# A change to a kernel

A Trainium2 kernel in Tile. Each change is traced through the code before it is run; then its result is given, and at the end why.

## The inputs

From the reference program:

~~~python
D_MODEL = 1024
BATCH = 1
SEQ = 512
DEPTH = 2
DEC_BATCH = 1
DEC_SEQ = 512
PAST_LEN = 128
PLE_DIM = 256
GRID_W = 64
N_BRANCH = 4
BRANCH_W = D_MODEL // 2
RET_HEADS = 4
RET_QK = BRANCH_W // (2 * RET_HEADS)
RET_V = BRANCH_W // RET_HEADS
RET_CHUNK = 128
ROPE_BASE = 10000.0
NAT_HEADS = 8
NAT_HD = BRANCH_W // NAT_HEADS
NAT_WIN_ROWS = 8
NAT_WIN_COLS = 16
LRU_BLOCKS = 8
LRU_BW = BRANCH_W // LRU_BLOCKS
LRU_CONV = 4
LRU_C = 8.0
HGRN_HEADS = 4
HGRN_DK = BRANCH_W // HGRN_HEADS
HGRN_DV = BRANCH_W // HGRN_HEADS
HGRN_CHUNK = 32
EPS = 1e-6
IN_SPLIT_SIZES = (
    RET_HEADS * RET_QK, RET_HEADS * RET_QK, RET_HEADS * RET_V, BRANCH_W,
    BRANCH_W, BRANCH_W, BRANCH_W, BRANCH_W,
    BRANCH_W, BRANCH_W,
    HGRN_HEADS * HGRN_DK, HGRN_HEADS * HGRN_DK, HGRN_HEADS * HGRN_DK,
    HGRN_HEADS * HGRN_DV, BRANCH_W,
)
W_IN = sum(IN_SPLIT_SIZES)
IN_SPLIT_POINTS = tuple(int(c) for c in np.cumsum(IN_SPLIT_SIZES)[:-1])
F32 = jnp.float32
~~~

The reference program's inputs, by name, type and shape:

~~~text
x_prompt: float32 [1, 512, 1024]
x_sample: float32 [1, 512, 1024]
p_prompt: float32 [2, 1, 512, 256]
p_sample: float32 [2, 1, 512, 256]
norm_mix: float32 [2, 1024]
w_in: float32 [2, 1024, 7168]
ret_decay_logit: float32 [2, 2, 4]
nat_rpb: float32 [2, 8, 15, 31]
lru_conv_w: float32 [2, 4, 512]
lru_conv_b: float32 [2, 512]
lru_wa: float32 [2, 2, 8, 64, 64]
lru_ba: float32 [2, 2, 512]
lru_wx: float32 [2, 2, 8, 64, 64]
lru_bx: float32 [2, 2, 512]
lru_lambda: float32 [2, 2, 512]
hgrn_lb_logits: float32 [2, 2, 512]
hgrn_norm: float32 [2, 512]
w_branch: float32 [2, 4, 512, 1024]
w_merge: float32 [2, 4, 1024, 1024]
w_out: float32 [2, 1024, 1024]
ple_norm: float32 [2, 1024]
w_ple_gate: float32 [2, 1024, 1024]
w_ple_proj: float32 [2, 256, 1024]
final_norm: float32 [1024]
~~~

## The kernel

This version passes the check below. Parts that the changes do not touch are left out, as marked.

~~~python
import itertools
from contextlib import ExitStack
import numpy as np
import concourse.bass as bass
import concourse.tile as tile
from concourse import bacc, mybir
from concourse.bass_utils import run_bass_kernel_spmd
F32 = mybir.dt.float32
F32R = mybir.dt.float32r
U8 = mybir.dt.uint8
AF = mybir.ActivationFunctionType
ALU = mybir.AluOpType
AX = mybir.AxisListType
PSUM = bass.MemoryType.PSUM
DRAM = bass.MemoryType.DRAM
P = 128
T = 512
DM = 1024
KD = 8
DEPTH = 2
EPS = 1e-6
END = object()
SPLIT = np.cumsum([0, 256, 256, 512, 512, 512, 512, 512, 512, 512, 512, 512, 512, 512, 512, 512])
(C_RQ, C_RK, C_RV, C_RG, C_NQ, C_NK, C_NV, C_NG, C_LX, C_LG, C_HQ, C_HFF, C_HFB, C_HI, C_HG) = [
    int(c) for c in SPLIT[:-1]]
# ... lines 26 to 59 left out
UNITS = unit_list()
UIDX = {u: i for i, u in enumerate(UNITS)}
NU = len(UNITS)
VOFF = {}
_n = 0
for _l in range(DEPTH):
    for _name, _w in (("mix", 8), ("ple", 8), ("gain", 4), ("cw", 16), ("cb", 4), ("ba", 8), ("bx", 8)):
        VOFF[(_name, _l)] = _n
        _n += _w
VOFF["fin"] = _n
_n += 8
VOFF["sp"] = _n
_n += 32
VOFF["lb"] = _n
_n += 16
NVEC = _n
class Trunk:
    def __init__(self, ctx, tc, io, order, dbg=None):
        self.tc = tc
        self.nc = tc.nc
        self.io = io
        self.order = order
        self.dbg = dbg or {}
        self.sb = ctx.enter_context(tc.tile_pool(name="sb", bufs=1))
        self.ps = ctx.enter_context(tc.tile_pool(name="ps", bufs=1, space=PSUM))
        self.dr = ctx.enter_context(tc.tile_pool(name="dr", bufs=1, space=DRAM))
    def s2(self, name):
        return self.sb.tile([P, T], F32, tag="s2", name=name, bufs=9)
    def k4(self, name, dt=F32):
        return self.sb.tile([P, 2, T], dt, tag="k4", name=name, bufs=16)
    def flat(self, name, w):
        return self.k4(name)[:].rearrange("p a t -> p (a t)")[:, 0:w]
    def b8(self, name, dt=F32):
        return self.sb.tile([P, 4, T], dt, tag="b8", name=name, bufs=5)
    def m2(self, name):
        return self.sb.tile([P, T], F32, tag="m2", name=name, bufs=8)
    def tiny(self, name, w=4):
        return self.sb.tile([P, w], F32, tag=f"tiny{w}", name=name, bufs=6)
    def mm(self, name):
        return self.ps.tile([P, T], F32, tag="mm", name=name, bufs=4)
    def co(self, name):
        return self.ps.tile([P, T], F32, tag="co", name=name, bufs=4)
    @staticmethod
    def view(t, off, dims):
        ap = t[:] if not isinstance(t, bass.AP) else t
        return bass.AP(ap.tensor, ap.offset + off, [list(ap.ap[0])] + [list(d) for d in dims])
    def setup(self):
        nc, sb, io = self.nc, self.sb, self.io
        def const(name, shape, src):
            t = sb.tile(shape, F32, tag=name, name=name)
            nc.sync.dma_start(out=t, in_=src)
            return t
        self.vec = const("vec", [P, NVEC], io["vec"])
        self.ident = const("ident", [P, P], io["ident"])
        self.cmask = const("cmask", [P, 3, 32], io["cmask"])
        lv = self.flat("lvf", 5 * P).rearrange("p (a t) -> p a t", t=P)
        nc.sync.dma_start(out=lv, in_=io["lvl"])
        self.lvl = sb.tile([P, 5, P], U8, tag="lvl", name="lvl")
        nc.gpsimd.tensor_copy(self.lvl, lv)
        self.ones = sb.tile([P, 1], F32, tag="ones", name="ones")
        nc.vector.memset(self.ones, 1.0)
        self.mhalf = sb.tile([P, 4], F32, tag="mhalf", name="mhalf")
        nc.vector.memset(self.mhalf, -0.5)
        V = nc.vector
        vec = self.vec
        def keep(name, w):
            return sb.tile([P, w], F32, tag=name, name=name)
        x = vec[:, VOFF["sp"]:VOFF["sp"] + 32]
        sp = self.sp = keep("spv", 32)
        ax, u, s, q = keep("sp_a", 32), keep("sp_u", 32), keep("sp_s", 32), keep("sp_q", 32)
        V.tensor_scalar(out=ax, in0=x, scalar1=-1.0, scalar2=None, op0=ALU.mult)
        V.tensor_tensor(out=ax, in0=ax, in1=x, op=ALU.max)
        nc.scalar.activation(u, ax, AF.Exp, scale=-1.0)
        V.tensor_scalar_add(s, u, 2.0)
        V.reciprocal(s, s)
        V.tensor_mul(s, s, u)
        V.tensor_mul(u, s, s)
        V.tensor_scalar(out=q, in0=u, scalar1=2.0 / 17.0, scalar2=None, op0=ALU.mult)
        for n in range(7, 0, -1):
            V.scalar_tensor_tensor(out=q, in0=q, scalar=2.0 / (2 * n + 1), in1=u, op0=ALU.add, op1=ALU.mult)
        V.scalar_tensor_tensor(out=q, in0=q, scalar=2.0, in1=s, op0=ALU.add, op1=ALU.mult)
        V.tensor_scalar(out=sp, in0=x, scalar1=-1.0, scalar2=0.0, op0=ALU.mult, op1=ALU.max)
        V.tensor_add(sp, sp, q)
        self.cA = keep("cA", 16)
        V.tensor_scalar(out=self.cA, in0=sp[:, 0:16], scalar1=-4.0, scalar2=None, op0=ALU.mult)
        self.lgam = keep("lgam", 16)
        V.tensor_scalar(out=self.lgam, in0=sp[:, 16:32], scalar1=-1.0, scalar2=None, op0=ALU.mult)
        lo = VOFF["lb"]
        a0, a1 = vec[:, lo:lo + 8], vec[:, lo + 8:lo + 16]
        mx, e0, e1, rs, lb = keep("lb_m", 8), keep("lb_e0", 8), keep("lb_e1", 8), keep("lb_r", 8), keep("lb_v", 16)
        V.tensor_tensor(out=mx, in0=a0, in1=a1, op=ALU.max)
        V.tensor_sub(e0, a0, mx)
        V.tensor_sub(e1, a1, mx)
        nc.scalar.activation(e0, e0, AF.Exp)
        nc.scalar.activation(e1, e1, AF.Exp)
        V.tensor_add(rs, e0, e1)
        V.reciprocal(rs, rs)
# ... lines 157 to 162 left out
        V.tensor_scalar(out=self.fa, in0=lb, scalar1=-0.5, scalar2=0.5, op0=ALU.mult, op1=ALU.add)
        V.tensor_scalar(out=self.fb, in0=lb, scalar1=0.5, scalar2=0.5, op0=ALU.mult, op1=ALU.add)
        V.tensor_scalar(out=self.ka, in0=self.fa, scalar1=0.5, scalar2=None, op0=ALU.mult)
        V.tensor_scalar(out=self.nka, in0=self.fa, scalar1=-0.5, scalar2=None, op0=ALU.mult)
# ... lines 167 to 171 left out
        self.hh = sb.tile([P, KD, T], F32R, tag="hh", name="hh")
        self.hl = sb.tile([P, KD, T], F32R, tag="hl", name="hl")
        self.R = [sb.tile([P, 4], F32, tag=f"R{g}", name=f"R{g}") for g in range(2)]
        self.bd = sb.tile([P, 16, 64], F32, tag="bd", name="bd")
    def vcol(self, name, l, i):
        o = (VOFF[name] if l is None else VOFF[(name, l)]) + i
        return self.vec[:, o:o + 1]
    def split(self, src, hi, lo, scale=1.0):
        nc = self.nc
        nc.scalar.activation(hi, src, AF.Copy, scale=scale)
        if scale == 1.0:
            nc.vector.tensor_sub(lo, src, hi.bitcast(F32))
        else:
            nc.vector.scalar_tensor_tensor(out=lo, in0=src, scalar=scale, in1=hi.bitcast(F32), op0=ALU.mult,
                                           op1=ALU.subtract)
    def weights(self, l, unit):
        nc, sb = self.nc, self.sb
        i = UIDX[unit]
        raw = sb.tile([P, DM], F32, tag="wr", name=f"wr{i}", bufs=3)
        nc.sync.dma_start(out=raw, in_=self.io["wu"][l, i])
        hi = sb.tile([P, DM], F32R, tag="wh", name=f"wh{i}", bufs=2)
        lo = sb.tile([P, DM], F32R, tag="wl", name=f"wl{i}", bufs=2)
        self.split(raw, hi[:], lo[:])
        return hi, lo
    def mm3(self, out, wh, wl, xh, xl, start, stop):
        t = self.nc.tensor
        t.matmul(out, lhsT=wh, rhs=xh, start=start, stop=False)
        t.matmul(out, lhsT=wh, rhs=xl, start=False, stop=False)
        t.matmul(out, lhsT=wl, rhs=xh, start=False, stop=stop)
    def ztile(self, l, unit, xh=None, xl=None, bank=None):
        wh, wl = self.weights(l, unit)
        ps = (bank or self.mm)("z")
# ... lines 204 to 210 left out
    def vproj(self, l, base, out):
        ps = [self.mm(f"v{c}") for c in range(4)]
        for q in range(4):
            wh, wl = self.weights(l, ("v", base, q))
            for kk in range(2):
                k = 2 * q + kk
                w = slice(512 * kk, 512 * kk + 512)
                for c in range(4):
                    t = slice(128 * c, 128 * c + 128)
                    self.mm3(ps[c], self.hh[:, k, t], self.hl[:, k, t], wh[:, w], wl[:, w], k == 0, k == KD - 1)
                if k < KD - 1:
                    yield
        V = self.b8("V")
        for c in range(4):
            self.nc.scalar.activation(V[:, c], ps[c], AF.Copy)
        out["V"] = V
        yield
    def rcol(self, sq, n, r):
        nc = self.nc
        c1 = self.co("ss")
        for c in range(4):
            nc.tensor.matmul(c1[:, c:c + 1], lhsT=sq[:, 128 * c:128 * c + 128], rhs=self.ones, start=True, stop=True)
        ms = self.tiny("ms")
        nc.vector.tensor_scalar(out=ms, in0=c1[:, 0:4], scalar1=1.0 / n, scalar2=EPS, op0=ALU.mult, op1=ALU.add)
        nc.gpsimd.tensor_tensor(out=r, in0=ms, in1=self.mhalf, op=ALU.pow)
    def rrow(self, r):
        c2 = self.co("rr")
        for c in range(4):
            self.nc.tensor.matmul(c2[:, 128 * c:128 * c + 128], lhsT=r[:, c:c + 1].to_broadcast([P, P]),
                                  rhs=self.ident, start=True, stop=True)
        return c2
    def rinv(self, sq, n):
        r = self.tiny("rt")
        self.rcol(sq, n, r)
        return self.rrow(r)
    def sumsq(self, acc, x, first, eng=None):
        nc = self.nc
        if first:
            nc.scalar.activation(acc, x, AF.Square)
        else:
            s = self.s2("sq")
            nc.scalar.activation(s, x, AF.Square)
            (eng or nc.gpsimd).tensor_tensor(out=acc, in0=acc, in1=s, op=ALU.add)
    def whole(self, gen):
        try:
            while True:
                next(gen)
        except StopIteration as e:
            return e.value
    def silu2(self, l, unit, name):
        nc = self.nc
        ps = self.whole(self.ztile(l, unit, bank=self.co))
        th = self.s2("th")
        nc.scalar.activation(th, ps, AF.Tanh, scale=0.5)
        g = self.s2(name)
        nc.vector.scalar_tensor_tensor(out=g, in0=th, scalar=1.0, in1=ps, op0=ALU.add, op1=ALU.mult)
        return g
    def finish_head(self, o, gate, gain, name, out):
        nc = self.nc
        sq = self.s2("osq")
        nc.scalar.activation(sq, o, AF.Square)
        t = self.s2("ot")
        if gain is None:
            nc.vector.tensor_mul(t, o, gate)
        else:
            nc.vector.scalar_tensor_tensor(out=t, in0=o, scalar=gain, in1=gate, op0=ALU.mult, op1=ALU.mult)
        yield
        r = self.tiny("rt")
        self.rcol(sq, 128, r)
        yield
        nc.vector.tensor_mul(t, t, self.rrow(r))
        out.append(self.out_pair(t, name))
        yield
    def out_pair(self, t, name):
        b = self.k4("bo" + name, F32R)
        self.split(t, b[:, 0], b[:, 1], 0.5)
        return b
    def x_src(self, g, l, m):
        return self.io["xT"][g, m] if l == 0 else self.x1[g][m]
    def norm_input(self, g, eng=None):
        acc = self.s2("acc")
        for m in range(8):
            x = self.s2("xin")
            self.nc.sync.dma_start(out=x, in_=self.io["xT"][g, m])
            self.sumsq(acc, x, m == 0, eng)
            yield
        self.rcol(acc, DM, self.R[g])
        yield
    def make_h(self, g, l):
        nc = self.nc
        r = self.rrow(self.R[g])
        for k in range(KD):
            x = self.s2("xh")
            nc.sync.dma_start(out=x, in_=self.x_src(g, l, k))
            nc.vector.scalar_tensor_tensor(out=x, in0=x, scalar=self.vcol("mix", l, k), in1=r, op0=ALU.mult,
                                           op1=ALU.mult)
            self.split(x, self.hh[:, k], self.hl[:, k])
            yield
    def d_proj(self, l, n, out):
        nc = self.nc
        q = self.silu2(l, ("z", C_HQ + 128 * n), "q2")
        yield
        f = self.k4("f")
        K = self.k4("K")
        for i, base in ((1, C_HFF), (0, C_HFB)):
            z = yield from self.ztile(l, ("z", base + 128 * n))
            th = self.s2("th")
            nc.scalar.activation(th, z, AF.Tanh, scale=0.5)
            c = 8 * l + 4 * (1 - i) + n
# ... lines 320 to 323 left out
            if i == 0:
                Q = self.k4("Q")
# ... lines 326 to 331 left out
    def hat(self, t, m, b0, size):
        return self.view(t, b0, [[2 * m, size // (2 * m)], [T + m, 2], [1, m]])
    def d_hat(self, K, m):
        kc = self.s2("kc")
        self.nc.scalar.activation(self.view(kc, 0, [[2 * m, T // (2 * m)], [m, 2], [1, m]]), self.hat(K, m, 0, T),
                                  AF.Copy)
        return kc
    def d_low(self, bank, col, kf, qf):
        for b in range(16):
            r0 = 32 * (b % 4)
            self.nc.tensor.matmul(bank[r0:r0 + 32, col + 32 * (b // 4):col + 32 * (b // 4) + 32], lhsT=kf(32 * b),
                                  rhs=qf(32 * b), start=True, stop=True, tile_position=(0, r0))
    def d_core(self, l, n, st, V, out):
        Q, f, K, q, ks, kc = st[n]
        nc = self.nc
        view = self.view
        AT = self.b8("AT")
        ac = self.sb.tile([P, P], F32, tag="ac", name="ac", bufs=2)
        bank = self.co("by")
        self.d_low(bank, 0, lambda o: ks[:, o:o + 32], lambda o: q[:, o:o + 32])
        m = 1
        while m <= 256:
            if m == 8:
                bank = self.co("bx")
            if m <= 16:
                self.d_low(bank, {1: 128, 2: 256, 4: 384, 8: 0, 16: 128}[m], lambda o: kc[:, o:o + 32],
                           lambda o: self.hat(Q, m, o, 32))
            elif m == 32:
                for b in range(8):
                    r0 = 64 * (b % 2)
                    c0 = 256 + 64 * (b // 2)
                    nc.tensor.matmul(bank[r0:r0 + 64, c0:c0 + 64], lhsT=kc[:, 64 * b:64 * b + 64],
                                     rhs=self.hat(Q, m, 64 * b, 64), start=True, stop=True, tile_position=(0, r0))
            elif m == 64:
                c64 = self.co("c64")
                for c in range(4):
                    nc.tensor.matmul(c64[:, 128 * c:128 * c + 128], lhsT=kc[:, 128 * c:128 * c + 128],
                                     rhs=self.hat(Q, m, 128 * c, 128), start=True, stop=True)
            elif m == 128:
                c128 = self.co("c128")
                for c in range(4):
                    d = c % 2
                    o = c ^ 1
                    nc.tensor.matmul(c128[:, 128 * c:128 * c + 128], lhsT=K[:, d, 128 * c:128 * c + 128],
                                     rhs=Q[:, 1 - d, 128 * o:128 * o + 128], start=True, stop=True)
            else:
                c256 = [self.co("c256") for _ in range(2)]
                for half in range(2):
                    for i in range(2):
                        c = 2 * half + i
                        nc.tensor.matmul(c256[half][:, 256 * i:256 * i + 256],
                                         lhsT=K[:, half, 128 * c:128 * c + 128],
                                         rhs=Q[:, 1 - half, 256 * (1 - half):256 * (1 - half) + 256], start=True,
                                         stop=True)
            if m < 256:
                n2 = T // (2 * m)
                full = [[T + m, 2], [2 * m, n2], [1, m]]
                qv, kv = view(Q, 0, full), view(K, 0, full)
                tq = view(f, 1, [[T - 1, 2], [2, n2], [0, m]])
                tk = view(f, T + 1, [[-(T + 1), 2], [2, n2], [0, m]])
                nc.gpsimd.tensor_tensor(out=kv, in0=kv, in1=tk, op=ALU.mult)
                nc.vector.tensor_tensor(out=qv, in0=qv, in1=tq, op=ALU.mult)
                if m < 64:
                    kc = self.d_hat(K, 2 * m)
                if m < 128:
                    nc.vector.tensor_tensor(out=f[:, :, 0:n2], in0=view(f, 0, [[T, 2], [2, n2]]),
                                            in1=view(f, 1, [[T, 2], [2, n2]]), op=ALU.mult)
            if m == 4:
                nc.scalar.activation(ac, bank[:, 0:128], AF.Copy)
                for i in range(3):
                    nc.vector.copy_predicated(ac, self.lvl[:, i], bank[:, 128 * i + 128:128 * i + 256])
            elif m == 32:
                for i in range(2):
                    nc.vector.copy_predicated(ac, self.lvl[:, 3 + i], bank[:, 128 * i:128 * i + 128])
                for r in range(2):
                    p = slice(64 * r, 64 * r + 64)
                    nc.scalar.activation(view(AT[p], 64 * r, [[T + 128, 4], [1, 64]]),
                                         bank[p, 256:512].rearrange("p (c t) -> p c t", t=64), AF.Copy)
                for r in range(4):
                    p = slice(32 * r, 32 * r + 32)
                    nc.scalar.activation(view(AT[p], 32 * r, [[T + 128, 4], [1, 32]]),
                                         ac[p].rearrange("p (c t) -> p c t", t=32), AF.Copy)
            elif m == 64:
                for r in range(2):
                    p = slice(64 * r, 64 * r + 64)
                    nc.scalar.activation(view(AT[p], 64 - 64 * r, [[T + 128, 4], [1, 64]]),
                                         view(c64[p], 64 - 64 * r, [[128, 4], [1, 64]]), AF.Copy)
            elif m == 128:
                nc.scalar.activation(view(AT, 128, [[2 * T + 256, 2], [T - 128, 2], [1, 128]]),
                                     c128[:].rearrange("p (a b t) -> p a b t", b=2, t=128), AF.Copy)
            elif m == 256:
                for half in range(2):
                    nc.scalar.activation(AT[:, 2 * half:2 * half + 2, 256 * (1 - half):256 * (1 - half) + 256],
                                         c256[half][:].rearrange("p (a t) -> p a t", t=256), AF.Copy)
            m *= 2
            yield
        gate = self.silu2(l, ("z", C_HG + 128 * n), "G")
        yield
        o = self.co("do")
        for c in range(4):
            nc.tensor.matmul(o, lhsT=V[:, c, 128 * n:128 * n + 128], rhs=AT[:, c], start=c == 0, stop=c == 3)
        yield from self.finish_head(o, gate, self.vcol("gain", l, n), f"d{n}", out)
    def a_proj(self, l, out):
        nc = self.nc
        yield from self.vproj(l, C_RV, out)
        cs = self.k4("cs")
        nc.sync.dma_start(out=cs[:, 0], in_=self.io["cos"])
        nc.sync.dma_start(out=cs[:, 1], in_=self.io["sin"])
        for nm, base, scale in (("q", C_RQ, 1.0), ("k", C_RK, 0.125)):
            raw = self.k4("raw")
            for i in range(2):
                z = yield from self.ztile(l, ("z", base + 128 * i))
                nc.scalar.activation(raw[:, i], z, AF.Copy, scale=scale)
                if i == 0:
                    yield
            sw = self.k4("sw")
            for b in range(4):
                nc.sync.dma_start(out=sw[32 * b:32 * b + 32], in_=raw[32 * (b ^ 1):32 * (b ^ 1) + 32])
            for i in range(2):
                nc.vector.tensor_mul(raw[:, i], raw[:, i], cs[:, 0])
                nc.gpsimd.tensor_mul(sw[:, i], sw[:, i], cs[:, 1])
                nc.vector.tensor_add(raw[:, i], raw[:, i], sw[:, i])
            out[nm] = raw
            yield
    def a_core(self, l, st, out):
        V, q, k = st["V"], st["q"], st["k"]
        for n in range(4):
            yield from self.a_head(l, n, V, q, k, out)
    def a_head(self, l, n, V, q, k, out):
        nc = self.nc
        dist = self.flat("dist", 896)
        nc.sync.dma_start(out=dist, in_=self.io["dist"])
        band = self.flat("band", 896)
        c0, c1 = 8 * l + n, 8 * l + 4 + n
        nc.vector.tensor_scalar(out=band, in0=dist, scalar1=self.lgam[:, c0:c0 + 1], scalar2=None, op0=ALU.mult)
        nc.vector.scalar_tensor_tensor(out=band, in0=dist, scalar=self.sp[:, 16 + c1:17 + c1], in1=band,
                                       op0=ALU.mult, op1=ALU.min)
        nc.scalar.activation(band, band, AF.Exp)
        nc.gpsimd.tensor_add(band[:, 384:512], band[:, 384:512], self.ident)
        yield
        S = self.b8("S")
        p0 = 64 * (n % 2)
        kt, qt = k[p0:p0 + 64, n // 2], q[p0:p0 + 64, n // 2]
        for c in range(4):
            ps = self.co("as")
            nc.tensor.matmul(ps, lhsT=kt[:, 128 * c:128 * c + 128], rhs=qt, start=True, stop=True)
            nc.vector.tensor_mul(S[:, c], ps, band[:, 384 - 128 * c:896 - 128 * c])
            if c == 1:
                yield
        gate = self.silu2(l, ("z", C_RG + 128 * n), "G")
        yield
        o = self.co("ao")
        for c in range(4):
            nc.tensor.matmul(o, lhsT=V[:, c, 128 * n:128 * n + 128], rhs=S[:, c], start=c == 0, stop=c == 3)
        yield from self.finish_head(o, gate, None, f"a{n}", out)
    def b_proj(self, l, out):
        nc = self.nc
        yield from self.vproj(l, C_NV, out)
        V = out["V"]
        vs = self.dr.tile([8, 64, T], F32, tag="vs", name="vs", bufs=2)
        nc.sync.dma_start(out=vs[:].rearrange("(c a) b f -> (a b) c f", a=2), in_=V)
        vsrc = []
        for b, ks in enumerate((0, 8, 24, 32)):
            if b % 2 == 0:
                t = self.b8("vb")
            for hf in range(2):
                nc.sync.dma_start(out=t[:, 2 * (b % 2) + hf], in_=vs[4 * hf:4 * hf + 4, ks:ks + 32, :])
            vsrc.append([t[:, 2 * (b % 2)], t[:, 2 * (b % 2) + 1]])
        out["v"] = vsrc
        for nm, base, scale in (("q", C_NQ, 0.125), ("k", C_NK, 1.0)):
            out[nm] = []
            for i in range(4):
                if i % 2 == 0:
                    out[nm].append(self.k4("nqk"))
                z = yield from self.ztile(l, ("z", base + 128 * i))
                d = out[nm][i // 2][:, i % 2]
                if nm == "q":
                    nc.scalar.activation(d.rearrange("p (b r i) -> p r b i", b=4, i=16),
                                         z[:].rearrange("p (r b i) -> p r b i", b=4, i=16), AF.Copy, scale=scale)
                else:
                    nc.scalar.activation(d, z, AF.Copy, scale=scale)
                yield
    def b_soft(self, l, h, q, k):
# ... lines 515 to 523 left out
        p0 = 64 * (h % 2)
        qh = q[h // 4][p0:p0 + 64, (h // 2) % 2]
        kh = k[h // 4][p0:p0 + 64, (h // 2) % 2].rearrange("p (r c) -> p r c", c=64)
        S = self.k4("S")
# ... lines 528 to 545 left out
    def b_turn(self, S, pr):
        pt = self.co("bt")
        for i in range(4):
            self.nc.tensor.transpose(pt[:, 128 * i:128 * i + 128],
                                     S[:, 2 * pr + i // 2, 128 * (i % 2):128 * (i % 2) + 128], self.ident)
        t = self.s2("pt")
        self.nc.scalar.activation(t, pt, AF.Copy)
        return t
    def b_val(self, o, pair, pr, pts, vsrc):
        for i in range(2):
            b = 2 * pr + i
            for hf in range(2):
                for e in range(2):
                    h = 2 * pair + e
                    self.nc.tensor.matmul(o[64 * e:64 * e + 64, 128 * b:128 * b + 128],
                                          lhsT=vsrc[b][hf][:, 64 * h:64 * h + 64],
                                          rhs=pts[e][:, 256 * i + 128 * hf:256 * i + 128 * hf + 128], start=hf == 0,
                                          stop=hf == 1, tile_position=(0, 64 * e))
    def b_pair(self, l, pair, Ss, vsrc, out):
        nc = self.nc
        p0 = [self.b_turn(Ss[e], 0) for e in range(2)]
# ... lines 567 to 571 left out
        gate = self.silu2(l, ("z", C_NG + 128 * pair), "G")
# ... lines 573 to 578 left out
        yield
    def b_core(self, l, st, out):
        q, k, v = st["q"], st["k"], st["v"]
        done = object()
        prev = iter(())
        for pair in range(4):
# ... lines 585 to 593 left out
    def c_proj(self, l, out):
# ... lines 595 to 597 left out
        X = self.b8("X")
# ... lines 599 to 633 left out
        nc.scalar.activation(u, u, AF.Sqrt, scale=-0.25)
        nc.gpsimd.tensor_mul(ix, ix, u)
        gate = self.silu2(l, ("z", C_LG + 128 * t), "G")
# ... lines 637 to 675 left out
    def w_out(self, g, l, out):
        nc = self.nc
        xh, xl = [t[:, 0] for t in self.mhl], [t[:, 1] for t in self.mhl]
        acc = out["acc"] = self.s2("acc")
        out["x"], out["h"] = [], []
        for m in range(8):
# ... lines 682 to 696 left out
            yield
    def p_load(self, g, l, st):
        nc = self.nc
        st["p"] = []
# ... lines 701 to 706 left out
    def ple(self, g, l, st):
# ... lines 708 to 726 left out
        for m in range(8):
# ... lines 728 to 737 left out
            if l < DEPTH - 1:
                self.x1[g][m] = self.dr.tile([P, T], F32, tag=f"x{g}_{m}", name=f"x{g}_{m}")
                nc.sync.dma_start(out=self.x1[g][m], in_=xs[m])
            yield
        st["acc2"] = acc
    def close(self, g, l, st):
        nc = self.nc
        if l < DEPTH - 1:
# ... lines 746 to 754 left out
    def show(self, name, bo):
        if name in self.dbg:
            for n in range(4):
                for i in range(2):
                    self.nc.sync.dma_start(out=self.dbg[name][n, i], in_=bo[n][:, i].bitcast(F32))
    @staticmethod
    def mix(dense, *sides):
        credit = [0.0] * len(sides)
        for _ in dense:
            for i, (gen, rate) in enumerate(sides):
                credit[i] += rate
                while credit[i] >= 1.0:
                    credit[i] -= 1.0
                    next(gen, None)
    @staticmethod
    def drain(*gens):
        for g in gens:
            for _ in g:
                pass
    def layer(self, g, l, nxt, prev):
        chain = itertools.chain
        sa, sb_, sc, sd = {}, {}, {}, {}
        a, b, c, d, dst = [], [], [], [], []
        self.mg, self.mhl = [None] * 8, [None] * 8
        self.mix(self.b_proj(l, sb_), (prev, 0.5))
        self.drain(prev)
        bcore = self.b_core(l, sb_, b)
        self.mix(self.a_proj(l, sa), (bcore, 1.0))
        self.mix(chain(self.vproj(l, C_HI, sd), self.c_proj(l, sc)), (bcore, 1.4))
        self.drain(bcore)
        self.show("B", b)
        acore = self.a_core(l, sa, a)
        self.mix(self.d_proj(l, 0, dst), (acore, 1.0))
        ccore = chain(*[self.c_tile(l, t, sc["X"], c) for t in range(4)])
        dcore = [self.d_core(l, n, dst, sd["V"], d) for n in range(4)]
        self.mix(self.merge(l, 1, b, True, False), (acore, 1.0), (dcore[0], 0.35))
        self.drain(acore)
        self.show("A", a)
        self.mix(self.d_proj(l, 1, dst), (dcore[0], 1.0), (ccore, 0.5))
        self.mix(self.merge(l, 0, a, False, False), (chain(dcore[0], dcore[1]), 0.7), (ccore, 0.5))
        self.mix(self.d_proj(l, 2, dst), (chain(dcore[0], dcore[1]), 1.0), (ccore, 0.5))
        self.drain(dcore[0], ccore)
        self.show("C", c)
        self.mix(self.d_proj(l, 3, dst), (dcore[1], 1.0), (dcore[2], 0.5))
        self.mix(self.merge(l, 2, c, False, False), (chain(dcore[1], dcore[2]), 1.0), (dcore[3], 0.7))
        self.drain(*dcore)
        self.show("D", d)
        self.drain(self.merge(l, 3, d, False, True))
        st = {}
        self.p_load(g, l, st)
        side = iter(()) if nxt is None else self.make_h(*nxt)
        self.mix(self.w_out(g, l, st), (side, 0.5))
        self.drain(side)
        self.drain(self.ple(g, l, st))
        return self.close(g, l, st)
    def run(self):
        self.x1 = {0: [None] * 8, 1: [None] * 8}
        self.setup()
        gs = sorted({g for g, l in self.order})
        self.drain(self.norm_input(gs[0], self.nc.vector))
        self.drain(self.make_h(*self.order[0]))
        prev = itertools.chain(*[self.norm_input(g) for g in gs[1:]])
        for i, (g, l) in enumerate(self.order):
            prev = self.layer(g, l, self.order[i + 1] if i + 1 < len(self.order) else None, prev)
        self.drain(prev)
def _pack_unit(w, l, u):
    if u[0] == "z":
        return w["w_in"][l][:, u[1]:u[1] + 128].reshape(8, 128, 128).transpose(1, 0, 2)
    if u[0] == "v":
        return w["w_in"][l][256 * u[2]:256 * u[2] + 256, u[1]:u[1] + 512].reshape(2, 128, 512).transpose(1, 0, 2)
    if u[0] == "br":
        return w["w_branch"][l, u[1]][:, 256 * u[2]:256 * u[2] + 256].reshape(4, 128, 2, 128).transpose(1, 2, 0, 3)
    if u[0] == "pp":
        return w["w_ple_proj"][l][:, 512 * u[1]:512 * u[1] + 512].reshape(2, 128, 4, 128).transpose(1, 2, 0, 3)
    src = {"mg": lambda: w["w_merge"][l, u[1]], "wo": lambda: w["w_out"][l], "pg": lambda: w["w_ple_gate"][l]}[u[0]]()
    return src[:, 128 * u[-1]:128 * u[-1] + 128].reshape(8, 128, 128).transpose(1, 0, 2)
def _arrays(w):
# ... lines 832 to 841 left out
    vec = np.zeros((P, NVEC), f)
    def put(off, arr):
        arr = np.asarray(arr).reshape(-1, P).T
        vec[:, off:off + arr.shape[1]] = arr
    for l in range(DEPTH):
        put(VOFF[("mix", l)], w["norm_mix"][l])
        put(VOFF[("ple", l)], w["ple_norm"][l])
        put(VOFF[("gain", l)], w["hgrn_norm"][l])
        put(VOFF[("cw", l)], w["lru_conv_w"][l].reshape(4, 4, P).transpose(1, 0, 2))
        put(VOFF[("cb", l)], w["lru_conv_b"][l])
        put(VOFF[("ba", l)], w["lru_ba"][l])
        put(VOFF[("bx", l)], w["lru_bx"][l])
        put(VOFF["sp"] + 8 * l, w["lru_lambda"][l])
        put(VOFF["lb"] + 8 * l, w["hgrn_lb_logits"][l])
        vec[:, VOFF["sp"] + 16 + 8 * l:VOFF["sp"] + 24 + 8 * l] = w["ret_decay_logit"][l].reshape(1, 8)
    put(VOFF["fin"], w["final_norm"])
    a["vec"] = vec
    a["rpb"] = np.pad(w["nat_rpb"], ((0, 0), (0, 0), (0, 0), (16, 16)))[:, :, ::-1, ::-1]
    lru = np.stack([w["lru_wa"], w["lru_wx"]], axis=2)
    a["lru"] = lru.reshape(DEPTH, 4, 4, 2, 64, 64).transpose(0, 3, 4, 1, 2, 5).reshape(DEPTH, 2, 64, 16, 64)
    a["ident"] = np.eye(P, dtype=f)
    inv = np.power(f(10000.0), -(np.arange(32, dtype=f) / f(32))).astype(f)
    ang = np.arange(T, dtype=f)[None, :] * inv[:, None]
    cos, sin = np.cos(ang.astype(np.float64)).astype(f), np.sin(ang.astype(np.float64)).astype(f)
    a["cos"] = np.tile(cos, (4, 1))
    a["sin"] = np.concatenate([-sin, sin, -sin, sin])
    a["dist"] = (np.arange(896)[None, :] - 384 - np.arange(P)[:, None]).astype(f)
    s, t = np.arange(P)[:, None] % 32, np.arange(P)[None, :] % 32
    a["lvl"] = np.stack([((s // m) ^ 1) == (t // m) for m in (1, 2, 4, 8, 16)], axis=1).astype(f)
    i, j = np.arange(P)[:, None] % 16, np.arange(32)[None, :]
    cm = []
    for b, ks in ((0, 0), (1, 8), (3, 32)):
        ws = np.clip(16 * b + i - 8, 0, 48)
        cm.append(np.where((ks + j >= ws) & (ks + j < ws + 16), 0.0, -1e30))
    a["cmask"] = np.stack(cm, axis=1).astype(f)
    return {k: np.ascontiguousarray(v) for k, v in a.items()}
def build(nc, arrays, order=((0, 0), (1, 0), (0, 1), (1, 1)), dbg=()):
    io = {k: nc.dram_tensor(k, v.shape, mybir.dt.from_np(v.dtype), kind="ExternalInput").ap()
          for k, v in arrays.items()}
    io["yT"] = nc.dram_tensor("yT", (2, 8, P, T), F32, kind="ExternalOutput").ap()
    d = {k: nc.dram_tensor("dbg" + k, (4, 2, P, T), F32, kind="ExternalOutput").ap() for k in dbg}
# ... lines 883 to 886 left out
def kernel(**inputs):
    w = {k: np.asarray(v) for k, v in inputs.items()}
    arrays = _arrays(w)
    nc = bacc.Bacc("TRN2", target_bir_lowering=False, num_devices=1)
    build(nc, arrays)
    r = run_bass_kernel_spmd(nc, [arrays], core_ids=[0])
    y = r.results[0]["yT"].reshape(2, DM, T)
    return (np.ascontiguousarray(y[0].T)[None], np.ascontiguousarray(y[1].T)[None])
~~~

## The check

Each version is built for the chip and then run in the instruction-level simulator with its race detector on. The run must end, and the outputs must be finite and agree with the reference within bounds. A version can fail by a data race, a semaphore race, a deadlock, NaN or inf, wrong values, a read of memory that it has not written, or a refusal by the build. The simulator fills memory that was never written with NaN and refuses most reads of bytes that still belong to an earlier tile. Tile gives a tile its slot at its first write; tiles of one tag take their slots in the order in which the code first writes them, while other ready work may be reordered; a deadlock over slots is found when the kernel is built. The race detector takes semaphore waits and drains, with what follows from them, as order. Queue order serves between TensorE's matmuls and transposes, except in the row-tile case below; on another engine it does not order a compute instruction's write after an earlier compute instruction's read, whatever the distance. It also counts as data races, when nothing orders them, two engines on one PSUM bank and 32-partition quadrant, reads included; two matmuls from different row tiles of one tiling mode into one bank and quadrant; and two Pool instructions in which different Q7 cores both read or both write the same 16 partitions, the cores being counted from each operand's start partition. A wait on an engine's compute instruction covers its earlier compute instructions. Most reads of SBUF or PSUM bytes last written under another tensor's name are refused, padding included.

## Change 1, to the kernel above

~~~diff
--- before.py
+++ after.py
@@ -69,7 +69,7 @@
 VOFF["fin"] = _n
 _n += 8
 VOFF["sp"] = _n
-_n += 32
+_n += 40
 VOFF["lb"] = _n
 _n += 16
 NVEC = _n
@@ -84,9 +84,9 @@
         self.ps = ctx.enter_context(tc.tile_pool(name="ps", bufs=1, space=PSUM))
         self.dr = ctx.enter_context(tc.tile_pool(name="dr", bufs=1, space=DRAM))
     def s2(self, name):
-        return self.sb.tile([P, T], F32, tag="s2", name=name, bufs=9)
+        return self.sb.tile([P, T], F32, tag="s2", name=name, bufs=11)
     def k4(self, name, dt=F32):
-        return self.sb.tile([P, 2, T], dt, tag="k4", name=name, bufs=16)
+        return self.sb.tile([P, 2, T], dt, tag="k4", name=name, bufs=14)
     def flat(self, name, w):
         return self.k4(name)[:].rearrange("p a t -> p (a t)")[:, 0:w]
     def b8(self, name, dt=F32):
@@ -112,6 +112,7 @@
         self.vec = const("vec", [P, NVEC], io["vec"])
         self.ident = const("ident", [P, P], io["ident"])
         self.cmask = const("cmask", [P, 3, 32], io["cmask"])
+        self.ktab = const("ktab", [P, 16], io["ktab"])
         lv = self.flat("lvf", 5 * P).rearrange("p (a t) -> p a t", t=P)
         nc.sync.dma_start(out=lv, in_=io["lvl"])
         self.lvl = sb.tile([P, 5, P], U8, tag="lvl", name="lvl")
@@ -124,9 +125,9 @@
         vec = self.vec
         def keep(name, w):
             return sb.tile([P, w], F32, tag=name, name=name)
-        x = vec[:, VOFF["sp"]:VOFF["sp"] + 32]
-        sp = self.sp = keep("spv", 32)
-        ax, u, s, q = keep("sp_a", 32), keep("sp_u", 32), keep("sp_s", 32), keep("sp_q", 32)
+        x = vec[:, VOFF["sp"]:VOFF["sp"] + 40]
+        sp = self.sp = keep("spv", 40)
+        ax, u, s, q = keep("sp_a", 40), keep("sp_u", 40), keep("sp_s", 40), keep("sp_q", 40)
         V.tensor_scalar(out=ax, in0=x, scalar1=-1.0, scalar2=None, op0=ALU.mult)
         V.tensor_tensor(out=ax, in0=ax, in1=x, op=ALU.max)
         nc.scalar.activation(u, ax, AF.Exp, scale=-1.0)
@@ -142,8 +143,13 @@
         V.tensor_add(sp, sp, q)
         self.cA = keep("cA", 16)
         V.tensor_scalar(out=self.cA, in0=sp[:, 0:16], scalar1=-4.0, scalar2=None, op0=ALU.mult)
-        self.lgam = keep("lgam", 16)
-        V.tensor_scalar(out=self.lgam, in0=sp[:, 16:32], scalar1=-1.0, scalar2=None, op0=ALU.mult)
+        self.lgam = keep("lgam", 24)
+        V.tensor_scalar(out=self.lgam, in0=sp[:, 16:40], scalar1=-1.0, scalar2=None, op0=ALU.mult)
+        self.kdec = keep("kdec", 16)
+        V.tensor_mul(self.kdec, self.lgam[:, 0:16], self.ktab)
+        nc.scalar.activation(self.kdec, self.kdec, AF.Exp)
+        self.gdec = keep("gdec", 8)
+        nc.scalar.activation(self.gdec, self.lgam[:, 16:24], AF.Exp, scale=128.0)
         lo = VOFF["lb"]
         a0, a1 = vec[:, lo:lo + 8], vec[:, lo + 8:lo + 16]
         mx, e0, e1, rs, lb = keep("lb_m", 8), keep("lb_e0", 8), keep("lb_e1", 8), keep("lb_r", 8), keep("lb_v", 16)
@@ -287,21 +293,31 @@
         return b
     def x_src(self, g, l, m):
         return self.io["xT"][g, m] if l == 0 else self.x1[g][m]
-    def norm_input(self, g, eng=None):
+    def norm_input(self, g, eng=None, keep=None):
         acc = self.s2("acc")
+        if keep is not None:
+            for m in range(8):
+                keep.append(self.m2("x"))
+                self.nc.scalar.dma_start(out=keep[m], in_=self.io["xT"][g, m])
         for m in range(8):
-            x = self.s2("xin")
-            self.nc.sync.dma_start(out=x, in_=self.io["xT"][g, m])
+            if keep is not None:
+                x = keep[m]
+            else:
+                x = self.s2("xin")
+                self.nc.sync.dma_start(out=x, in_=self.io["xT"][g, m])
             self.sumsq(acc, x, m == 0, eng)
             yield
         self.rcol(acc, DM, self.R[g])
         yield
-    def make_h(self, g, l):
+    def make_h(self, g, l, kept=None):
         nc = self.nc
         r = self.rrow(self.R[g])
         for k in range(KD):
-            x = self.s2("xh")
-            nc.sync.dma_start(out=x, in_=self.x_src(g, l, k))
+            if kept:
+                x = kept[k]
+            else:
+                x = self.s2("xh")
+                nc.sync.dma_start(out=x, in_=self.x_src(g, l, k))
             nc.vector.scalar_tensor_tensor(out=x, in0=x, scalar=self.vcol("mix", l, k), in1=r, op0=ALU.mult,
                                            op1=ALU.mult)
             self.split(x, self.hh[:, k], self.hl[:, k])
@@ -345,12 +361,12 @@
         Q, f, K, q, ks, kc = st[n]
         nc = self.nc
         view = self.view
-        AT = self.b8("AT")
+        AT = self.s2("AT")
         ac = self.sb.tile([P, P], F32, tag="ac", name="ac", bufs=2)
         bank = self.co("by")
         self.d_low(bank, 0, lambda o: ks[:, o:o + 32], lambda o: q[:, o:o + 32])
         m = 1
-        while m <= 256:
+        while m <= 64:
             if m == 8:
                 bank = self.co("bx")
             if m <= 16:
@@ -367,35 +383,17 @@
                 for c in range(4):
                     nc.tensor.matmul(c64[:, 128 * c:128 * c + 128], lhsT=kc[:, 128 * c:128 * c + 128],
                                      rhs=self.hat(Q, m, 128 * c, 128), start=True, stop=True)
-            elif m == 128:
-                c128 = self.co("c128")
-                for c in range(4):
-                    d = c % 2
-                    o = c ^ 1
-                    nc.tensor.matmul(c128[:, 128 * c:128 * c + 128], lhsT=K[:, d, 128 * c:128 * c + 128],
-                                     rhs=Q[:, 1 - d, 128 * o:128 * o + 128], start=True, stop=True)
-            else:
-                c256 = [self.co("c256") for _ in range(2)]
-                for half in range(2):
-                    for i in range(2):
-                        c = 2 * half + i
-                        nc.tensor.matmul(c256[half][:, 256 * i:256 * i + 256],
-                                         lhsT=K[:, half, 128 * c:128 * c + 128],
-                                         rhs=Q[:, 1 - half, 256 * (1 - half):256 * (1 - half) + 256], start=True,
-                                         stop=True)
-            if m < 256:
-                n2 = T // (2 * m)
-                full = [[T + m, 2], [2 * m, n2], [1, m]]
-                qv, kv = view(Q, 0, full), view(K, 0, full)
-                tq = view(f, 1, [[T - 1, 2], [2, n2], [0, m]])
-                tk = view(f, T + 1, [[-(T + 1), 2], [2, n2], [0, m]])
-                nc.gpsimd.tensor_tensor(out=kv, in0=kv, in1=tk, op=ALU.mult)
-                nc.vector.tensor_tensor(out=qv, in0=qv, in1=tq, op=ALU.mult)
-                if m < 64:
-                    kc = self.d_hat(K, 2 * m)
-                if m < 128:
-                    nc.vector.tensor_tensor(out=f[:, :, 0:n2], in0=view(f, 0, [[T, 2], [2, n2]]),
-                                            in1=view(f, 1, [[T, 2], [2, n2]]), op=ALU.mult)
+            n2 = T // (2 * m)
+            full = [[T + m, 2], [2 * m, n2], [1, m]]
+            qv, kv = view(Q, 0, full), view(K, 0, full)
+            tq = view(f, 1, [[T - 1, 2], [2, n2], [0, m]])
+            tk = view(f, T + 1, [[-(T + 1), 2], [2, n2], [0, m]])
+            nc.gpsimd.tensor_tensor(out=kv, in0=kv, in1=tk, op=ALU.mult)
+            nc.vector.tensor_tensor(out=qv, in0=qv, in1=tq, op=ALU.mult)
+            if m < 64:
+                kc = self.d_hat(K, 2 * m)
+            nc.vector.tensor_tensor(out=f[:, :, 0:n2], in0=view(f, 0, [[T, 2], [2, n2]]),
+                                    in1=view(f, 1, [[T, 2], [2, n2]]), op=ALU.mult)
             if m == 4:
                 nc.scalar.activation(ac, bank[:, 0:128], AF.Copy)
                 for i in range(3):
@@ -405,31 +403,53 @@
                     nc.vector.copy_predicated(ac, self.lvl[:, 3 + i], bank[:, 128 * i:128 * i + 128])
                 for r in range(2):
                     p = slice(64 * r, 64 * r + 64)
-                    nc.scalar.activation(view(AT[p], 64 * r, [[T + 128, 4], [1, 64]]),
+                    nc.scalar.activation(view(AT[p], 64 * r, [[128, 4], [1, 64]]),
                                          bank[p, 256:512].rearrange("p (c t) -> p c t", t=64), AF.Copy)
                 for r in range(4):
                     p = slice(32 * r, 32 * r + 32)
-                    nc.scalar.activation(view(AT[p], 32 * r, [[T + 128, 4], [1, 32]]),
+                    nc.scalar.activation(view(AT[p], 32 * r, [[128, 4], [1, 32]]),
                                          ac[p].rearrange("p (c t) -> p c t", t=32), AF.Copy)
             elif m == 64:
                 for r in range(2):
                     p = slice(64 * r, 64 * r + 64)
-                    nc.scalar.activation(view(AT[p], 64 - 64 * r, [[T + 128, 4], [1, 64]]),
+                    nc.scalar.activation(view(AT[p], 64 - 64 * r, [[128, 4], [1, 64]]),
                                          view(c64[p], 64 - 64 * r, [[128, 4], [1, 64]]), AF.Copy)
-            elif m == 128:
-                nc.scalar.activation(view(AT, 128, [[2 * T + 256, 2], [T - 128, 2], [1, 128]]),
-                                     c128[:].rearrange("p (a b t) -> p a b t", b=2, t=128), AF.Copy)
-            elif m == 256:
-                for half in range(2):
-                    nc.scalar.activation(AT[:, 2 * half:2 * half + 2, 256 * (1 - half):256 * (1 - half) + 256],
-                                         c256[half][:].rearrange("p (a t) -> p a t", t=256), AF.Copy)
             m *= 2
             yield
+        KT = self.k4("KT")
+        for d in range(2):
+            pt = self.co("kt")
+            for i in range(3):
+                c = (i, 3 - i)[d]
+                nc.tensor.transpose(pt[:, 128 * i:128 * i + 128], K[:, d, 128 * c:128 * c + 128], self.ident)
+            nc.scalar.activation(KT[:, d, 0:384], pt[:, 0:384], AF.Copy)
+        yield
+        St = self.k4("St")
+        for d in range(2):
+            ps = self.co("ks")
+            for i in range(3):
+                c = (i, 3 - i)[d]
+                nc.tensor.matmul(ps[:, 128 * i:128 * i + 128], lhsT=KT[:, d, 128 * i:128 * i + 128],
+                                 rhs=V[:, c, 128 * n:128 * n + 128], start=True, stop=True)
+            nc.scalar.activation(St[:, d, 0:128], ps[:, 0:128], AF.Copy)
+            for i in range(1, 3):
+                c = (i, 3 - i)[d]
+                nc.vector.scalar_tensor_tensor(out=St[:, d, 128 * i:128 * i + 128],
+                                               in0=St[:, d, 128 * i - 128:128 * i], scalar=f[:, 1 - d, c:c + 1],
+                                               in1=ps[:, 128 * i:128 * i + 128], op0=ALU.mult, op1=ALU.add)
+        yield
         gate = self.silu2(l, ("z", C_HG + 128 * n), "G")
         yield
         o = self.co("do")
         for c in range(4):
-            nc.tensor.matmul(o, lhsT=V[:, c, 128 * n:128 * n + 128], rhs=AT[:, c], start=c == 0, stop=c == 3)
+            t = slice(128 * c, 128 * c + 128)
+            nc.tensor.matmul(o[:, t], lhsT=V[:, c, 128 * n:128 * n + 128], rhs=AT[:, t], start=True, stop=False)
+            if c > 0:
+                nc.tensor.matmul(o[:, t], lhsT=St[:, 0, 128 * c - 128:128 * c], rhs=Q[:, 1, t], start=False,
+                                 stop=c == 3)
+            if c < 3:
+                nc.tensor.matmul(o[:, t], lhsT=St[:, 1, 128 * (2 - c):128 * (3 - c)], rhs=Q[:, 0, t], start=False,
+                                 stop=True)
         yield from self.finish_head(o, gate, self.vcol("gain", l, n), f"d{n}", out)
     def a_proj(self, l, out):
         nc = self.nc
@@ -453,37 +473,97 @@
                 nc.vector.tensor_add(raw[:, i], raw[:, i], sw[:, i])
             out[nm] = raw
             yield
+    def a_tables(self, l, out):
+        nc = self.nc
+        dist = self.s2("dist")
+        nc.sync.dma_start(out=dist[:, 0:256], in_=self.io["dist"])
+        band, qd = self.s2("band"), self.s2("qd")
+        for n in range(4):
+            c0, c1 = 8 * l + n, 8 * l + 4 + n
+            b = band[:, 128 * n:128 * n + 128]
+            nc.vector.tensor_scalar(out=b, in0=dist[:, 0:128], scalar1=self.lgam[:, c0:c0 + 1], scalar2=None,
+                                    op0=ALU.mult)
+            nc.vector.scalar_tensor_tensor(out=b, in0=dist[:, 0:128], scalar=self.sp[:, 16 + c1:17 + c1], in1=b,
+                                           op0=ALU.mult, op1=ALU.min)
+            c = 16 + 4 * l + n
+            nc.scalar.activation(qd[:, 128 * n:128 * n + 128], dist[:, 128:256], AF.Exp, scale=self.lgam[:, c:c + 1])
+        nc.scalar.activation(band, band, AF.Exp)
+        b = band[:].rearrange("p (n t) -> p n t", t=P)
+        nc.gpsimd.tensor_tensor(out=b, in0=b, in1=self.ident[:].unsqueeze(1).to_broadcast([P, 4, P]), op=ALU.add)
+        out["band"], out["qd"] = band, qd
     def a_core(self, l, st, out):
         V, q, k = st["V"], st["q"], st["k"]
-        for n in range(4):
-            yield from self.a_head(l, n, V, q, k, out)
-    def a_head(self, l, n, V, q, k, out):
-        nc = self.nc
-        dist = self.flat("dist", 896)
-        nc.sync.dma_start(out=dist, in_=self.io["dist"])
-        band = self.flat("band", 896)
-        c0, c1 = 8 * l + n, 8 * l + 4 + n
-        nc.vector.tensor_scalar(out=band, in0=dist, scalar1=self.lgam[:, c0:c0 + 1], scalar2=None, op0=ALU.mult)
-        nc.vector.scalar_tensor_tensor(out=band, in0=dist, scalar=self.sp[:, 16 + c1:17 + c1], in1=band,
-                                       op0=ALU.mult, op1=ALU.min)
-        nc.scalar.activation(band, band, AF.Exp)
-        nc.gpsimd.tensor_add(band[:, 384:512], band[:, 384:512], self.ident)
-        yield
-        S = self.b8("S")
-        p0 = 64 * (n % 2)
-        kt, qt = k[p0:p0 + 64, n // 2], q[p0:p0 + 64, n // 2]
+        self.a_tables(l, st)
+        for pair in range(2):
+            yield from self.a_pair(l, pair, st, out)
+    def a_pair(self, l, pair, st, out):
+        nc = self.nc
+        V, q, k, band, qd = st["V"], st["q"][:, pair], st["k"][:, pair], st["band"], st["qd"]
+        chunks = "p (c t) -> p c t"
+        qq, kk = self.k4("qq"), self.k4("kk")
+        for e in range(2):
+            for d in range(2):
+                nc.sync.dma_start(out=qq[64 * d:64 * d + 64, e], in_=q[64 * e:64 * e + 64])
+        pt = self.co("at")
         for c in range(4):
+            nc.tensor.transpose(pt[:, 128 * c:128 * c + 128], k[:, 128 * c:128 * c + 128], self.ident)
+        for e in range(2):
+            n = 2 * pair + e
+            for d in range(2):
+                col = 8 * l + 4 * d + n
+                nc.scalar.activation(self.view(kk, T * e + 64 * d, [[128, 4], [1, 64]]),
+                                     self.view(pt, 64 * e, [[128, 4], [1, 64]]), AF.Copy,
+                                     scale=self.kdec[:, col:col + 1])
+            x = qq[:, e].rearrange(chunks, t=P)
+            nc.gpsimd.tensor_tensor(out=x, in0=x, in1=qd[:, 128 * n:128 * n + 128].unsqueeze(1).to_broadcast([P, 4, P]),
+                                    op=ALU.mult)
+        yield
+        S = []
+        for e in range(2):
+            n = 2 * pair + e
+            r = slice(64 * e, 64 * e + 64)
             ps = self.co("as")
-            nc.tensor.matmul(ps, lhsT=kt[:, 128 * c:128 * c + 128], rhs=qt, start=True, stop=True)
-            nc.vector.tensor_mul(S[:, c], ps, band[:, 384 - 128 * c:896 - 128 * c])
-            if c == 1:
-                yield
-        gate = self.silu2(l, ("z", C_RG + 128 * n), "G")
-        yield
-        o = self.co("ao")
-        for c in range(4):
-            nc.tensor.matmul(o, lhsT=V[:, c, 128 * n:128 * n + 128], rhs=S[:, c], start=c == 0, stop=c == 3)
-        yield from self.finish_head(o, gate, None, f"a{n}", out)
+            for c in range(4):
+                t = slice(128 * c, 128 * c + 128)
+                nc.tensor.matmul(ps[:, t], lhsT=k[r, t], rhs=q[r, t], start=True, stop=True)
+            s = self.s2("S")
+            nc.vector.tensor_tensor(out=s[:].rearrange(chunks, t=P), in0=ps[:].rearrange(chunks, t=P),
+                                    in1=band[:, 128 * n:128 * n + 128].unsqueeze(1).to_broadcast([P, 4, P]),
+                                    op=ALU.mult)
+            S.append(s)
+        yield
+        sts = []
+        for e in range(2):
+            n = 2 * pair + e
+            ps = self.co("al")
+            for c in range(4):
+                t = slice(128 * c, 128 * c + 128)
+                nc.tensor.matmul(ps[:, t], lhsT=kk[:, e, t], rhs=V[:, c, 128 * n:128 * n + 128], start=True, stop=True)
+            s = self.s2("St")
+            for r, seq in ((slice(0, 64), (0, 1, 2)), (slice(64, 128), (3, 2, 1))):
+                step = 1 if r.start == 0 else -1
+                for i, c in enumerate(seq):
+                    o = s[r, 128 * (c + step):128 * (c + step) + 128]
+                    x = ps[r, 128 * c:128 * c + 128]
+                    if i == 0:
+                        nc.scalar.activation(o, x, AF.Copy)
+                    else:
+                        nc.vector.scalar_tensor_tensor(out=o, in0=s[r, 128 * c:128 * c + 128],
+                                                       scalar=self.gdec[r, 4 * l + n:4 * l + n + 1], in1=x,
+                                                       op0=ALU.mult, op1=ALU.add)
+            sts.append(s)
+        yield
+        for e in range(2):
+            n = 2 * pair + e
+            gate = self.silu2(l, ("z", C_RG + 128 * n), "G")
+            yield
+            o = self.co("ao")
+            for c in range(4):
+                t = slice(128 * c, 128 * c + 128)
+                nc.tensor.matmul(o[:, t], lhsT=V[:, c, 128 * n:128 * n + 128], rhs=S[e][:, t], start=True, stop=False)
+                r = (slice(64, 128), slice(0, 128), slice(0, 128), slice(0, 64))[c]
+                nc.tensor.matmul(o[:, t], lhsT=sts[e][r, t], rhs=qq[r, e, t], start=False, stop=True)
+            yield from self.finish_head(o, gate, None, f"a{n}", out)
     def b_proj(self, l, out):
         nc = self.nc
         yield from self.vproj(l, C_NV, out)
@@ -811,8 +891,9 @@
         self.x1 = {0: [None] * 8, 1: [None] * 8}
         self.setup()
         gs = sorted({g for g, l in self.order})
-        self.drain(self.norm_input(gs[0], self.nc.vector))
-        self.drain(self.make_h(*self.order[0]))
+        kept = []
+        self.drain(self.norm_input(gs[0], self.nc.vector, kept))
+        self.drain(self.make_h(*self.order[0], kept))
         prev = itertools.chain(*[self.norm_input(g) for g in gs[1:]])
         for i, (g, l) in enumerate(self.order):
             prev = self.layer(g, l, self.order[i + 1] if i + 1 < len(self.order) else None, prev)
@@ -853,7 +934,10 @@
         put(VOFF[("bx", l)], w["lru_bx"][l])
         put(VOFF["sp"] + 8 * l, w["lru_lambda"][l])
         put(VOFF["lb"] + 8 * l, w["hgrn_lb_logits"][l])
-        vec[:, VOFF["sp"] + 16 + 8 * l:VOFF["sp"] + 24 + 8 * l] = w["ret_decay_logit"][l].reshape(1, 8)
+        o = VOFF["sp"] + 16
+        vec[:, o + 8 * l:o + 8 + 8 * l] = w["ret_decay_logit"][l].reshape(1, 8)
+        vec[:64, o + 16 + 4 * l:o + 20 + 4 * l] = w["ret_decay_logit"][l, 0]
+        vec[64:, o + 16 + 4 * l:o + 20 + 4 * l] = w["ret_decay_logit"][l, 1]
     put(VOFF["fin"], w["final_norm"])
     a["vec"] = vec
     a["rpb"] = np.pad(w["nat_rpb"], ((0, 0), (0, 0), (0, 0), (16, 16)))[:, :, ::-1, ::-1]
@@ -865,7 +949,9 @@
     cos, sin = np.cos(ang.astype(np.float64)).astype(f), np.sin(ang.astype(np.float64)).astype(f)
     a["cos"] = np.tile(cos, (4, 1))
     a["sin"] = np.concatenate([-sin, sin, -sin, sin])
-    a["dist"] = (np.arange(896)[None, :] - 384 - np.arange(P)[:, None]).astype(f)
+    r, c = np.arange(P)[:, None], np.arange(P)[None, :]
+    a["dist"] = np.stack([c - r, np.where(r < 64, c + 1, P - c)], axis=1).astype(f)
+    a["ktab"] = np.where(np.arange(16)[None, :] % 8 < 4, P - 1 - r, r).astype(f)
     s, t = np.arange(P)[:, None] % 32, np.arange(P)[None, :] % 32
     a["lvl"] = np.stack([((s // m) ^ 1) == (t // m) for m in (1, 2, 4, 8, 16)], axis=1).astype(f)
     i, j = np.arange(P)[:, None] % 16, np.arange(32)[None, :]
~~~

### Trace

1. Hunks in order.
- `VOFF["sp"]` grows 32 to 40 columns; `lb` moves by 8.
- `s2` bufs 9 to 11, `k4` bufs 16 to 14.
- New const `ktab` [128,16].
- Softplus tiles 40 wide; `lgam` 24; new `kdec` (16), `gdec` (8).
- `norm_input`/`make_h`: group 0's x kept in eight `m2` tiles, loaded from the ACT queue.
- `d_core`: `AT` becomes `s2`; levels 128, 256 removed; new `KT`, `St` (k4), `kt`, `ks` (co); `do` split into four column groups.
- `a_tables`, `a_pair` replace `a_head`: `dist`, `band`, `qd`, `S`, `St` (s2), `qq`, `kk` (k4), `at`, `as`, `al`, `ao` (co).
- `run` passes `kept`.
- Host: extra logit columns, new `dist`, `ktab`.

2. Space. s2 +2×2 KiB, k4 −2×4 KiB: net −4 KiB; the new small tiles add under 1 KiB. PSUM stays 4+4 banks.

3. Host shapes. `c - r` is [128,128], the `where` is [128,128]; stack on axis 1 gives [128,2,128], 256 per partition, against `dist[:, 0:256]`. Counts agree, ranks differ; the passing `b_proj` loads a [4,32,512] source into a [128,512] slice, so rank alone is not matched there either. `ktab` broadcasts to [128,16]: columns 0-3 and 8-11 hold 127−r (forward), 4-7 and 12-15 hold r (backward). `lgam[:, 8l+4d+n]` has the same layout. Logits go to `sp`+32+4l..+36+4l, which is `lgam` column 16+4l+n and `gdec` column 4l+n. Rows below 64 are forward, rows above backward. All 40 columns are written.

4. Kept x. `m2` has `bufs=8` and eight tiles: exactly fits, released after `split` in `make_h`. `sumsq` reads x, the in-place multiply comes later through `r`, which depends on all squares. `order[0]` is (0,0) and `gs[0]` is 0, so source `xT[0]` is right.

5. `AT` coverage, per chunk of 128 columns. m=32 writes rows 0-63 × columns 0-63 and rows 64-127 × 64-127, then overwrites the 32×32 diagonals; m=64 writes rows 0-63 × 64-127 (offset 64) and rows 64-127 × 0-63 (offset 0). All 512 columns on all partitions are written before `rhs=AT[:, t]`.

6. Directions in `d_core`. The removed m=128 code: c=0, `K[:,0,chunk0]` with `Q[:,1,chunk1]`; so K[0] pairs with Q[1] on later chunks, K[1] with Q[0] on earlier. At m=64 the scaling still runs (it ran for m<256), so Q and K carry in-chunk decays. `f` was reduced for m<128, which includes 64: `f[:, :, 0:4]` are chunk totals. `tq` scales Q[0] by f[0] (offset 1) and Q[1] by f[1] (offset T); `tk` scales K[0] by f[1] (offset T+1). So the K[0]/Q[1] direction decays with f[1], and `f[:, 1 - d, c]` with d=0 is f[1]. d=0: St0 = kv0, St1 = St0·f1[1]+kv1, St2 = St1·f1[2]+kv2; output c uses slot c−1: c=1 slot 0, c=3 slot 2. d=1: chunks 3,2,1; St1 = kv3·f0[2]+kv2; output c uses slot 2−c: c=0 slot 2, c=2 slot 0. Only columns 0:384 of `KT`, `St`, `pt`, `ps` are written and read.

7. Groups in one bank, `do` and `ao`. The Trainium skill, PSUM, warns that a second `first_mm` clears the bits of the whole bank, which ruins a group still open. Here group c finishes (`stop=True`, or `stop=c == 3`) before group c+1 starts: c=0 start, backward stop; c=1,2 start, forward, backward stop; c=3 start, forward stop. Cleared bits leave finished data intact. In `d_core` every operand spans 128 rows.

8. Retention values. `kk` view offset 512e+64d, step 128: both halves of every chunk written, scaled per token row by γ^(127−r) or γ^r. `qq` rows 0-63 and 64-127 both take head e's q; `qd` is γf^(c+1) on top, γb^(128−c) below. Forward distance t+128−s = (127−s)+(t+1); backward s+128−t = s+(128−t). `gdec` = γ^128. `band`: min(lgam_f·d, sp_b·d) gives forward for d>0, backward for d<0, plus identity, as before.

9. Unwritten parts of `St` in `a_pair`. Rows 0-63 write chunks 1,2,3; rows 64-127 write 2,1,0. Reads: c=0 rows 64-127, c=1,2 all rows, c=3 rows 0-63. Each is written; the two holes are skipped. The `scalar_tensor_tensor` has `s[r]`, `gdec[r]` on the same start partition; one PSUM input. ACT and DVE on `ps` are one tile, serialized by Tile per bank.

10. Row tiles in `ao`: do two row tiles of one mode write one bank? Sequence into `o`: c=0 full matmul, then `lhsT=sts[e][64:128]`, `rhs=qq[64:128]`: 64 rows from partition 64, output 128 partitions, columns 0-127. c=1,2: four full matmuls. c=3: full, then `sts[e][0:64]`: 64 rows from partition 0, output 128 partitions, columns 384-511. The Trainium skill, TensorE, ties the row tile to the operands' start partition, so these are tiles (64,0) and (0,0) of the same 64×128 mode, on the same bank and all four quadrants. The check counts this pair as a race unless a wait orders them; queue order does not serve across row tiles, at any distance. Is there a wait? Between them TensorE waits only for `S`, `V`, `sts`, `qq`, all produced before the c=0 matmul and none downstream of it. Tile gives two TensorE instructions queue order only. The Trainium skill, PSUM, leaves synchronization between row tiles to software. Five full-array matmuls lie between, which likely separates them on the chip, but the detector's stated rule takes only waits and drains. The pair is unordered, first at l=0, pair 0, e=0.

11. Other row tiles. `as`: e=0 uses rows 0-63, e=1 rows 64-127, each with its own `self.co("as")` tile; slot reuse passes through the DVE read of the earlier tile.

12. GpSimd. `qq[:, e]` multiply and the `band` add span 128 partitions from 0, SBUF only; each core keeps its own 16.

13. Slots. s2 with 11: `a_pair` holds `band`, `qd`, two `S`, two `St`, then `th`, `G`, `osq`, `ot` in turn; `d_proj(0)` adds `q`, `th`, `kc`, possibly `ks`; `d_core` adds `AT`, `kc`. That nears 11. k4 with 14: q, k, four B outputs, `qq`, `kk`, `f`, `K`, `Q`, A outputs, later `KT`, `St`. Lines of `d_proj`, `merge`, `c_tile` that decide the peaks are left out; no cycle shows in the printed lines, since slots come from a free pool and short-lived tiles release.

14. Weighing. Values, coverage and accumulation flags close (steps 3-9). A slot deadlock at build would come first but is only possible and unshown. The pair of 64-row matmuls into `ao` is on every schedule; the one doubt is whether the detector lets the full-array matmuls between them order the pair. Forecast: a data race on the `ao` bank in the first `a_pair`.

Verdict before the run: it fails with a data race (chance of passing: 36 in 100).

### Result

The version failed with a data race.

~~~text
PsumBankConflict: PSUM bank conflict (core 0): PE WRITE(ao_2003) and the earlier PE WRITE(ao_2003) both use PSUM bank 1, partitions 0-31, and nothing orders them: the earlier instruction is PE instruction #1058 and engine PE is only synchronized with PE instructions through #1008. PSUM collision: two Tensor Engine matmuls from different row tiles (stationary operands at SBUF partitions 64 and 0, tiling mode 64x128) write the same PSUM bank quadrant (partitions 0-127 and 0-127) without ordering. The PE array runs different row tiles of one tiling mode concurrently; on trn2 this is NRT error 1004 (PSUM_COLLISION) at 4 or more fp32 columns per matmul and silently wrong sums at 1-2 columns.
Prior Instruction I-2005 :  PE Matmult wait:S[DVE_49]>=219 out=[dt.float32@ao_2003_set:[[512, 128], [1, 128]]] in=[dt.float32@qq_1835_set+65536:[[1024, 64], [1, 128]], dt.float32@St_1908_set+32768:[[512, 64], [1, 128]]] start_tensor_calc=False stop_tensor_calc=True tile_size=(64, 128) tile_position=(64, 0) 
Current Instruction I-2011 :  PE Matmult out=[dt.float32@ao_2003_set+384:[[512, 128], [1, 128]]] in=[dt.float32@qq_1835_set+384:[[1024, 64], [1, 128]], dt.float32@St_1908_set+384:[[512, 64], [1, 128]]] start_tensor_calc=False stop_tensor_calc=True tile_size=(64, 128) tile_position=(0, 0)  update:S[PE_49]+=8
~~~

## Trying a fix

Step 10 of the trace found this. PE instruction #1058, I-2011, is its c=3 matmul at tile_position (0, 0). The earlier I-2005 is its c=0 matmul at (64, 0). Both write ao_2003 in mode 64x128, and PE is synchronized only through #1008, so nothing orders them.

~~~diff
--- before.py
+++ after.py
@@ -552,4 +552,6 @@
                                                        scalar=self.gdec[r, 4 * l + n:4 * l + n + 1], in1=x,
                                                        op0=ALU.mult, op1=ALU.add)
+            nc.vector.memset(s[0:64, 0:128], 0.0)
+            nc.vector.memset(s[64:128, 384:512], 0.0)
             sts.append(s)
         yield
@@ -562,6 +564,5 @@
                 t = slice(128 * c, 128 * c + 128)
                 nc.tensor.matmul(o[:, t], lhsT=V[:, c, 128 * n:128 * n + 128], rhs=S[e][:, t], start=True, stop=False)
-                r = (slice(64, 128), slice(0, 128), slice(0, 128), slice(0, 64))[c]
-                nc.tensor.matmul(o[:, t], lhsT=sts[e][r, t], rhs=qq[r, e, t], start=False, stop=True)
+                nc.tensor.matmul(o[:, t], lhsT=sts[e][:, t], rhs=qq[:, e, t], start=False, stop=True)
             yield from self.finish_head(o, gate, None, f"a{n}", out)
     def b_proj(self, l, out):
~~~

Every matmul into `ao` now spans all 128 rows, so no two row tiles share its bank. The two holes of `St` are zeroed and `qq` is finite on all rows, so the sums stay the same. The memsets follow the first writes of `s`, run on the Vector engine and add no tile, so slot order and space stay. The main risk is a later fault that the first stop hid, in `d_core` or in left-out lines. Chance of passing: 82 in 100.

The patched version passed the check.

The run confirms that the row-tile pair was the fault and that it hid no other; the patched version was not run on a chip. The text before the patch misreads one number: in the message PE instruction #1058 is the earlier instruction, I-2005, and not I-2011. The patch cures the fault: no 64-row matmul writes `ao`, and zeroed blocks keep the sums. It gives up the skipped holes, at four small memsets per `a_pair`. Giving one of the two edge products its own `co` tile and adding it afterwards should also separate the pair, but was not run. No run tested either hunk alone.

## Why change 1 failed

The deciding rule stands in the message and in the Trainium skill, PSUM: matmuls from different row tiles of one tiling mode may not write one bank and 32-partition quadrant at the same time, whatever the columns, and software must order them. The earlier kernel's `ao` matmuls all spanned 128 rows, so queue order sufficed.

For a chip, the message says row tiles run concurrently. The Trainium skill, TensorE, says matmuls start and end in program order, which does not by itself keep two of them from overlapping. Five full-array matmuls lie between this pair, and no run shows whether they keep it apart. A real collision here is therefore unsettled.

The trace in hindsight. Step 10 decided it and holds. Step 13 rested on left-out lines of `d_proj`, `merge` and `c_tile`, and step 3 accepted the rank mismatch of `dist` partly on precedent. The builds and runs settle both: no slot deadlock, no refusal. The message settles step 14's doubt: full-array matmuls in between do not order the pair for the detector. The patched version keeps the arithmetic of steps 5-8, so the simulator agrees with it.

To carry over. Zeroing the holes and using all 128 rows avoids the pair.
